# A change to a kernel

A Trainium2 kernel in raw Bass for eight cores. Each change is traced through the code before it is run; then its result is given, and at the end why.

## The inputs

From the reference program:

~~~python
D_MODEL = 1024
BATCH = 4
SEQ = 4096
DEPTH = 2
D_MIX = D_MODEL
N_MIXERS = 4
D_GROUP = D_MIX // N_MIXERS
HEADS_PER_MIXER = 4
HEAD_DIM = D_GROUP // HEADS_PER_MIXER
CHUNK = 128
CONF_KERNEL = 31
POOL_WINDOWS = (2, 4, 8, 16)
SHORT_KERNEL = 3
N_EXPERTS = 16
N_EXPERT_GROUPS = 4
EXPERTS_PER_GROUP = N_EXPERTS // N_EXPERT_GROUPS
TOP_K = 2
D_EXPERT = 512
D_IN_GMLP = 2 * D_GROUP
D_IN_CONF = 2 * D_GROUP
D_IN_POOL = D_GROUP
D_IN_SCONV = 3 * D_GROUP
D_IN = D_IN_GMLP + D_IN_CONF + D_IN_POOL + D_IN_SCONV
ALPHA = (2 * DEPTH) ** 0.25
BETA = (8 * DEPTH) ** -0.25
LN_EPS = 1e-5
RMS_EPS = 1e-6
kernel_name = "hybrid_gmlp_conformer_pool_shortconv_sharedrouter_moe"
def setup_inputs(seed: int = 0) -> dict:
    key = jax.random.key(seed)
    ks = jax.random.split(key, 24)
    L = DEPTH
    def nrm(k, shape, scale):
        return jax.random.normal(k, shape, jnp.float32) * scale
    return {
        "x": nrm(ks[0], (BATCH, SEQ, D_MODEL), 1.0),
        "w_in": nrm(ks[1], (L, D_MODEL, D_IN), D_MODEL ** -0.5),
        "gm_ln_g": 1.0 + nrm(ks[2], (L, D_GROUP), 0.02),
        "gm_ln_b": nrm(ks[3], (L, D_GROUP), 0.02),
        "gm_w_s": nrm(ks[4], (L, HEADS_PER_MIXER, CHUNK, CHUNK), CHUNK ** -0.5),
        "gm_b_s": 1.0 + nrm(ks[5], (L, HEADS_PER_MIXER, CHUNK), 0.02),
        "cf_dw_w": nrm(ks[6], (L, CONF_KERNEL, D_GROUP), CONF_KERNEL ** -0.5),
        "cf_dw_b": nrm(ks[7], (L, D_GROUP), 0.02),
        "cf_ln_g": 1.0 + nrm(ks[8], (L, D_GROUP), 0.02),
        "cf_ln_b": nrm(ks[9], (L, D_GROUP), 0.02),
        "cf_pw": nrm(ks[10], (L, D_GROUP, D_GROUP), D_GROUP ** -0.5),
        "pool_w": nrm(ks[11], (L, len(POOL_WINDOWS), HEAD_DIM, HEAD_DIM), HEAD_DIM ** -0.5),
        "pool_scale": 1.0 + nrm(ks[12], (L, D_GROUP), 0.02),
        "sc_w": nrm(ks[13], (L, SHORT_KERNEL, D_GROUP), SHORT_KERNEL ** -0.5),
        "mix_norm_g": 1.0 + nrm(ks[14], (L, D_MIX), 0.02),
        "w_o": nrm(ks[15], (L, D_MIX, D_MODEL), BETA * D_MIX ** -0.5),
        "ln1_g": 1.0 + nrm(ks[16], (L, D_MODEL), 0.02),
        "ln1_b": nrm(ks[17], (L, D_MODEL), 0.02),
        "router_w": nrm(ks[18], (D_MODEL, N_EXPERTS), D_MODEL ** -0.5),
        "router_b": nrm(ks[19], (N_EXPERTS,), 0.01),
        "exp_w_gate": nrm(ks[20], (L, N_EXPERTS, D_MODEL, D_EXPERT), D_MODEL ** -0.5),
        "exp_w_up": nrm(ks[21], (L, N_EXPERTS, D_MODEL, D_EXPERT), D_MODEL ** -0.5),
        "exp_w_down": nrm(ks[22], (L, N_EXPERTS, D_EXPERT, D_MODEL), BETA * D_EXPERT ** -0.5),
        "ln2_g": 1.0 + nrm(ks[23], (L, D_MODEL), 0.02),
        "ln2_b": nrm(jax.random.fold_in(ks[23], 1), (L, D_MODEL), 0.02),
    }
~~~

## The kernel

This version passes the check below. Parts that the changes do not touch are left out, as marked.

~~~python
from contextlib import ExitStack
import numpy as np
import concourse.bass as bass
import concourse.mybir as mybir
from concourse.bass_utils import run_bass_kernel_spmd
F32 = mybir.dt.float32
BF16 = mybir.dt.bfloat16
I32 = mybir.dt.int32
U32 = mybir.dt.uint32
ALU = mybir.AluOpType
AF = mybir.ActivationFunctionType
AX = mybir.AxisListType
_DSZ = {F32: 4, BF16: 2, I32: 4, U32: 4}
L = 2
D = 1024
NCORES = 8
SEQ = 4096
TM = 2048
HALO = 128
T = TM + HALO
NT = T // 128
NE = 16
DE = 512
NB = 512
ALPHA = float((2 * L) ** 0.25)
LN_EPS = 1e-5
RMS_EPS = 1e-6
BLOCKS = [(0, 128), (128, 512), (640, 512), (1152, 512), (1664, 384), (2048, 128)]
XW = D + 4
NQ = 24
# ... lines 31 to 33 left out
NROWS = TRASH0 + 128
NPP = 90
PP_DW = 0
PP_DWB = 62
PP_CLG = 64
PP_CLB = 66
PP_PSC = 68
PP_SCW = 70
PP_MG = 76
PP_BS = 82
PP_PG = 86
PAIRS = [(0, 1), (1, 2), (2, 3), (0, 2), (1, 3), (0, 3)]
# ... lines 46 to 48 left out
        def even(t):
            a, b, c = sorted(t)
            return b - a == c - b
        def perms(xs):
            if not xs:
                yield []
            for i in range(len(xs)):
                for rest in perms(xs[:i] + xs[i + 1:]):
                    yield [xs[i]] + rest
# ... lines 58 to 62 left out
POSA, POSB = _pair_positions()
PRE = (0, 1, 2, 5, 7, 9, 11, 13)
TICKS = 38
NPOS = 14
class Buf:
    def __init__(self, handle, dtype, whole):
        self.h = handle
        self.dtype = dtype
        self.whole = whole
        self.entries = {}
# ... lines 73 to 89 left out
    def __init__(self, pool):
        self.pool = pool
        self.seq = None
        self.first = None
        self.last = None
        self.slot = None
        self.left = 0
        self.hist = {}
    def __call__(self, f0=0, f1=None, p0=0, p1=None, fn=None, dt=None):
        pl = self.pool
        if f1 is None:
            f1 = pl.F
        if p1 is None:
            p1 = pl.P
        assert 0 <= f0 < f1 <= pl.F and 0 <= p0 < p1 <= pl.P, (pl.name, f0, f1, p0, p1)
        return Ref(self, p0, p1, f0, f1, fn)
class Ref:
    __slots__ = ("tile", "p0", "p1", "f0", "f1", "fn")
    def __init__(self, tile, p0, p1, f0, f1, fn):
        self.tile = tile
        self.p0 = p0
        self.p1 = p1
        self.f0 = f0
        self.f1 = f1
        self.fn = fn
    def v(self, fn):
        g = self.fn
        return Ref(self.tile, self.p0, self.p1, self.f0, self.f1, fn if g is None else (lambda ap: fn(g(ap))))
    @property
    def box(self):
        t = self.tile.pool
        if t.whole:
            return (0, t.P, 0, t.F * t.esz)
        return (self.p0, self.p1, self.f0 * t.esz, self.f1 * t.esz)
    @property
    def n(self):
        return self.f1 - self.f0
    @property
    def buf(self):
        return self.tile.pool.slots[self.tile.slot]
    @property
    def ap(self):
        a = self.buf.h[self.p0:self.p1, self.f0:self.f1]
        return a if self.fn is None else self.fn(a)
def _ov(a, b):
    return a[0] < b[1] and b[0] < a[1] and a[2] < b[3] and b[2] < a[3]
def _cov(o, i):
    return o[0] <= i[0] and i[1] <= o[1] and o[2] <= i[2] and i[3] <= o[3]
class Op:
    __slots__ = ("E", "fn", "w", "r", "dur", "idx", "npred", "succ", "ready", "kind", "nbytes", "newt", "tiles", "tab",
                 "end", "prio", "engs", "deps", "sk", "val", "lag")
class Eng:
    def __init__(self, name, eng):
        self.name = name
        self.e = eng
        self.ticket = 0
        self.seen = {}
LAT = 0.14
DMA_BW = {"sp": 0.26e6, "pool": 0.34e6}
DMA_LAT = 2.0
class Prog:
    def __init__(self, nc, st):
        self.nc = nc
        self.st = st
# ... lines 154 to 159 left out
        self.ops = []
        self.sems = {}
        for E in self.engs:
            self.sems[E.name] = st.enter_context(nc.semaphore("t_" + E.name))
# ... lines 164 to 166 left out
        for E, n in ((self.sp, 24), (self.pool, 24)):
            for k in range(n):
                key = "d_%s%d" % (E.name, k)
                self.sems[key] = st.enter_context(nc.semaphore(key))
# ... lines 171 to 175 left out
    def sbpool(self, name, n, F, dt=F32, P=128):
        p = Pool(name, P, F, dt)
        for k in range(n):
            h = self.st.enter_context(self.nc.sbuf_tensor("s_%s%d" % (name, k), [P, F], dt))
            p.slots.append(Buf(h, dt, False))
        p.free = [(0.0, k) for k in range(n)]
        return p
    def sb(self, name, F, dt=F32, P=128):
        return Tile(self.sbpool(name, 1, F, dt, P))
    def dram(self, name, parts):
        p = Pool(name, 1, parts, F32)
        p.slots.append(Buf(None, F32, False))
        p.free = [(0.0, 0)]
        return Tile(p)
    def add(self, E, fn, w=(), r=(), dur=0.1, kind="c", nbytes=0, tab=None, deps=()):
        o = Op()
        o.E = E
        o.fn = fn
# ... lines 194 to 206 left out
        o.lag = 0.0
# ... lines 208 to 267 left out
    def schedule(self):
# ... lines 269 to 279 left out
        while len(order) < n:
# ... lines 281 to 316 left out
            E = o.E
# ... lines 318 to 379 left out
    def stuck(self, ready):
        out = []
        for E in self.engs:
            for o in sorted(ready[E.name], key=lambda o: o.prio)[:2]:
                out.append((E.name, o.idx, [(t.pool.name, t.seq, t.pool.next_seq, len(t.pool.free)) for t in o.tiles
                                            if t.slot is None]))
        return out
    def region(self, fn, w, r, engs, dur=0.4, E=None):
        o = self.add(E or self.dve, fn, w, r, dur, "r")
        o.engs = engs
        return o
    def _wait(self, E, sk, val):
        if E.seen.get(sk, 0) >= val:
            return
        E.e.wait_ge(self.sems[sk], val)
        E.seen[sk] = val
    def emit(self, order):
        for o in order:
            E = o.E
# ... lines 399 to 423 left out
                def wait(engs=o.engs, need=need):
                    for e in engs:
                        for sk, val in need.items():
                            if e.seen.get(sk, 0) < val:
                                e.e.wait_ge(self.sems[sk], val)
# ... lines 429 to 454 left out
def build(n_layers=L, stop=None):
    nc = bass.Bass("TRN2", target_bir_lowering=False)
    def din(name, shape):
        return nc.dram_tensor(name, list(shape), F32, kind="ExternalInput").ap()
# ... lines 459 to 474 left out
    xs_d = nc.dram_tensor("xs_rows", [NROWS, XW], F32).ap()
    x1_d = nc.dram_tensor("x1_rows", [T, D], F32).ap()
    bw_d = nc.dram_tensor("bw", [L, NE, 3, 128, 4096], BF16).ap()
    out_d = nc.dram_tensor("out", [TM, D], F32, kind="ExternalOutput").ap()
    with ExitStack() as st:
        pg = Prog(nc, st)
        PE, ACT, DVE, POOL, SP = pg.pe, pg.act, pg.dve, pg.pool, pg.sp
        KP = pg.sbpool("k", 11, 4096, BF16)
        XP = pg.sbpool("x", 9, XW)
        FP = pg.sbpool("f", 15, 544)
        HP = pg.sbpool("h", 4, 544, BF16)
        BP = pg.sbpool("b", 2, 1024, BF16)
        TP = pg.sbpool("t", 1, 1024, BF16)
        XO = pg.sbpool("xo", 1, XW)
        GO = pg.sbpool("go", 1, 32)
        CHP = pg.sbpool("ch", 2, 64, BF16)
        GP = pg.sbpool("g", 5, 256)
        GB = pg.sbpool("gb", 2, 256, BF16)
        SMP = pg.sbpool("sm", 10, 32)
        LP = pg.sbpool("lp", 1, 2048)
        RP = pg.sbpool("r", 6, 96)
        RBP = pg.sbpool("rb", 2, 112, BF16)
        PSP = Pool("ps", 128, 512, F32, True)
        PSP.names = []
        for k in range(8):
            h = st.enter_context(nc.psum_tensor("ps%d" % k, [128, 512], F32))
            PSP.slots.append(Buf(h, F32, True))
        PSP.free = [(0.0, k) for k in range(8)]
        IXP = pg.sbpool("ix", 2, 32, U32)
        YP = pg.sbpool("y", 2, 2048, BF16)
        OUTD = pg.dram("outd", 40)
        XSD = pg.dram("xsd", 32)
        SOD = pg.dram("sod", 40)
        ZD = pg.dram("zd", 32)
        BWD = [pg.dram("bwd%d" % l, NE * 3) for l in range(L)]
        cst = pg.sb("cst", 352)
        hm = pg.sb("hm", 2)
        rbb = pg.sb("rbb", NE)
        identb = pg.sb("identb", 128, BF16)
        uppb = pg.sb("uppb", 128, BF16)
        onesb = pg.sb("onesb", 128, BF16)
# ... lines 516 to 524 left out
        cntp = pg.sbpool("cnt", 2, NQ)
        gcntp = pg.sbpool("gcnt", 2, 4)
        spm = pg.sb("spm", NT)
        ovi = pg.sbpool("ovi", L, 4, I32)
        nspi = pg.sbpool("nspi", L, 1, I32)
        iota17 = pg.sb("iota17", NT)
        mark = st.enter_context(nc.sbuf_tensor("s_mark", [1, 60 * L], BF16))
        marks = [0]
        rgi = pg.sb("rgi", 32, I32)
        slotf = pg.sb("slotf", NT)
        sloti = pg.sb("sloti", NT, I32)
        tokf = pg.sb("tokf", NQ)
        toki = pg.sb("toki", NQ, I32)
# ... lines 538 to 548 left out
        def bank():
            return Tile(PSP)
        def b16(t, f0, f1):
            return t().v(lambda ap: ap.bitcast(BF16)[:, f0:f1])
        def cols(dst):
            return dst.n
        def mm(out, lhsT, rhs, start, stop, n=None, f32=False):
            n = n or rhs.n
            d = max(n, 200) / 2.2e3 * (4 if f32 else 1)
            pg.add(PE, lambda e: e.matmul(out.ap, lhsT.ap, rhs.ap, start=start, stop=stop), [out], [lhsT, rhs], d)
        def tr(out, in_):
            pg.add(PE, lambda e: e.transpose(out=out.ap, in_=in_.ap, identity=identb().ap), [out], [in_, identb()], 0.106)
        TABS = {AF.Ln: "le", AF.Exp: "le", AF.Silu: "si"}
        def act(out, in_, func, bias=None, scale=None, n=None):
            kw = {}
            if bias is not None:
                kw["bias"] = bias
            if scale is not None:
                kw["scale"] = scale
            rr = [in_] + [a for a in (bias, scale) if isinstance(a, Ref)]
            n = n or in_.n
            d = 0.2 + n * 0.00084 + 0.09 * (len(rr) - 1)
            pg.add(ACT, lambda e: e.activation(out=out.ap, in_=in_.ap, func=func,
                                               **{k: (a.ap if isinstance(a, Ref) else a) for k, a in kw.items()}),
                   [out], rr, d, tab=TABS.get(func))
        def val(s):
            return s.ap if isinstance(s, Ref) else s
        def dd(E, n, two):
            if E is POOL:
                return 0.15 + n * (0.0022 if two else 0.0013)
            return 0.13 + n * 0.0011
        def tt(E, out, a, b, op, n=None):
            pg.add(E, lambda e: e.tensor_tensor(out=out.ap, in0=a.ap, in1=b.ap, op=op), [out], [a, b],
                   dd(E, n or out.n, True))
        def ts(E, out, a, s1, op0, s2=None, op1=None, n=None):
            rr = [a] + [s for s in (s1, s2) if isinstance(s, Ref)]
            if op1 is None:
                fn = lambda e: e.tensor_scalar(out=out.ap, in0=a.ap, scalar1=val(s1), scalar2=None, op0=op0)
            else:
                fn = lambda e: e.tensor_scalar(out=out.ap, in0=a.ap, scalar1=val(s1), scalar2=val(s2), op0=op0, op1=op1)
            pg.add(E, fn, [out], rr, dd(E, n or out.n, False))
        def stt(out, a, s, b, op0, op1, n=None):
            rr = [a, b] + ([s] if isinstance(s, Ref) else [])
            pg.add(DVE, lambda e: e.scalar_tensor_tensor(out=out.ap, in0=a.ap, scalar=val(s), in1=b.ap, op0=op0, op1=op1),
                   [out], rr, dd(DVE, n or out.n, True) + 0.05)
        def cpy(E, out, in_, n=None):
            n = n or out.n
            if E is ACT:
                pg.add(E, lambda e: e.copy(out=out.ap, in_=in_.ap), [out], [in_], 0.2 + n * 0.00084)
            else:
                pg.add(E, lambda e: e.tensor_copy(out=out.ap, in_=in_.ap), [out], [in_], dd(E, n, False))
        def mset(E, out, v):
            pg.add(E, lambda e: e.memset(out.ap, v), [out], [], 0.1 + out.n * 0.001)
        def dma(E, out, in_, w, r, nbytes, deps=()):
            pg.add(E, lambda e: e.dma_start(out=val(out), in_=val(in_)), w, r, 1.0 if E is POOL else 0.08, "d", nbytes, deps=deps)
        def bns(out, in_, n=None):
            pg.add(DVE, lambda e: e.bn_stats(out=out.ap, in_=in_.ap), [out], [in_], 0.1 + (n or in_.n) * 0.00115)
        def bna(out, in_):
            pg.add(DVE, lambda e: e.bn_aggr(out=out.ap, in_=in_.ap), [out], [in_], 0.13)
        def rsum(out, in_, n):
            pg.add(DVE, lambda e: e.reduce_sum(out=out.ap, in_=in_.ap, axis=AX.X), [out], [in_], 0.07 + n * 0.00108)
        def rsq(out, in_, eps, scale=None):
            act(out, in_, AF.Ln, bias=eps, scale=scale)
            act(out, out, AF.Exp, scale=-0.5)
# ... lines 613 to 643 left out
        def newk():
            inuse[0] += 1
            return Tile(KP)
        def landed(k):
            return k is None or k in (copied[:-4] if ahead else copied)
        def drop(n, most=11):
            inuse[0] -= n
            while stream and stream[0] is not None and inuse[0] < most and landed(stream[0][0]):
                stream.pop(0)[1]()
        def halves(ap):
            return ap.rearrange("p (c n) -> p c n", c=2)
        def want_w_in(l, lw):
            lw.win = [None] * 4
            def piece(c):
                t = newk()
                dma(POOL, t().v(halves), halves(w_in_d[l, c]), [t()], [], 128 * 4096 * 4)
                t.load = pg.ops[-1]
                lw.win[c] = t
            for c in range(4):
                stream.append((None, lambda c=c: piece(c)))
        def want_w_o(l, lw):
            lw.wo = [None] * 2
            def piece(c):
                t = newk()
                dma(POOL, t().v(halves), halves(w_o_d[l, c]), [t()], lw.after, 128 * 4096 * 4, deps=lw.odeps)
                t.load = pg.ops[-1]
                lw.wo[c] = t
            for c in range(2):
                stream.append((None, lambda c=c: piece(c)))
        def expert_src(l, e, k):
            if k < 2:
                return halves, (wg_d, wu_d)[k][l, e].rearrange("(p c k) n -> p c (k n)", c=2, k=4)
            return halves, halves(wd_d[l, e])
        def copy_ahead(l, e, k):
            deps = pg.ops[-1:] + made[-3:-2]
            if l == 0:
                deps = deps + zeroed
            copied.append((l, e, k))
            v, src = expert_src(l, e, k)
            dma(POOL, v(bw_d[l, e, k]), src, [BWD[l](e * 3 + k, e * 3 + k + 1)], [], 128 * 4096 * 6, deps=deps)
            made.append(pg.ops[-1])
# ... lines 685 to 687 left out
        def tick(l):
            ticks[0] += 1
            while ahead and (3 * len(PRE) - len(ahead)) * TICKS < ticks[0] * 3 * len(PRE):
                copy_ahead(l, *ahead.pop(0))
        def want_expert(l, lw, e):
            lw.ex[e] = [None] * 3
            def piece(k):
                t = newk()
                if e in PRE:
                    b_ = BWD[l](e * 3 + k, e * 3 + k + 1)
                    dma(SP, t(), bw_d[l, e, k], [t()], [b_], 128 * 4096 * 2)
                else:
                    v, src = expert_src(l, e, k)
                    dma(POOL, t().v(v), src, [t()], lw.after, 128 * 4096 * 4)
                lw.ex[e][k] = t
            for k in range(3):
                stream.append(((l, e, k) if e in PRE else None, lambda k=k: piece(k)))
        def load_params(l, lw, deps=()):
# ... lines 706 to 724 left out
        def load_lnp(l, which, after=()):
            t = Tile(LP)
            dma(SP, t(), lnp_d[l, :, which * 2048:(which + 1) * 2048], [t()], list(after), 128 * 8192)
            return t
        def load_diag(lw):
            lw.dg = [newk(), newk()]
            for j in range(2):
                for k in range(31):
                    c = PP_DW + j * 31 + k
                    o = lw.dg[j](k * 128, (k + 1) * 128)
                    if k % 2:
                        ts(POOL, o, identb(), lw.pp(c, c + 1), ALU.mult, 0.0, ALU.add)
                    else:
                        act(o, identb(), AF.Identity, scale=lw.pp(c, c + 1))
        rsem = [st.enter_context(nc.semaphore("rg%d" % k)) for k in range(17)]
        for a, c in zip(rsem, rsem[1:]):
            assert c.num == a.num + 1
        rswd = [st.enter_context(nc.semaphore("rw%d" % k)) for k in range(L)]
        osem = [[st.enter_context(nc.semaphore("og%d_%d" % (g, k))) for k in range(5)] for g in range(4 * L)]
        regs = [nc.alloc_registers("og%d" % k) for k in range(5)]
        ENGN = [E.name for E in pg.engs]
        def done(E=DVE):
            marks[0] += 1
            o = mark[0:1, marks[0] - 1:marks[0]]
            if E is ACT:
                return nc.scalar.copy(out=o, in_=onesb(0, 1, 0, 1).ap)
            return E.e.memset(o, 0.0)
        class Chain:
            def __init__(self, sems):
                self.sems = sems
                self.keys = [PE, ACT, DVE, "load", "store"]
                self.count = [0] * 5
                self.seen = {}
                self.hist = {}
            def wait(self, E, k):
                if k >= 0 and self.seen.get((E.name, k), 0) < self.count[k]:
                    E.e.wait_ge(self.sems[k], self.count[k])
                    self.seen[(E.name, k)] = self.count[k]
            def do(self, E, fn, w, r, d=None):
                need = {}
                for lst, wr in ((r, False), (w, True)):
                    for t in lst:
                        for (k, kw), v in self.hist.setdefault(id(t), {}).items():
                            if (wr or kw or t.pool.whole) and not (E is PE and self.keys[k] is PE):
                                need[k] = max(need.get(k, 0), v)
                for k, v in need.items():
                    if self.seen.get((E.name, k), 0) < v:
                        E.e.wait_ge(self.sems[k], v)
                        self.seen[(E.name, k)] = v
                k = self.keys.index(d or E)
                self.count[k] += 16 if d else 1
                ins = fn(E.e)
                ins.then_inc(self.sems[k], 16 if d else 1)
                for t in r:
                    self.hist[id(t)][(k, False)] = self.count[k]
                for t in w:
                    self.hist[id(t)] = {(k, True): self.count[k]}
        class Steps:
            def __init__(self):
                self.count = {}
                self.seen = {}
                self.hist = {}
                self.nd = 0
            def sem(self, k):
                if k in ENGN:
                    return rsem[ENGN.index(k)]
                return rsem[5 + k[1]]
            def wait(self, E, k, v):
                if self.seen.get((E.name, k), 0) < v:
                    E.e.wait_ge(self.sem(k), v)
                    self.seen[(E.name, k)] = v
            def do(self, E, fn, w, r, d=False):
                need = {}
                for lst, wr in ((r, False), (w, True)):
                    for t in lst:
                        t = t.tile if isinstance(t, Ref) else t
                        for (k, kw), v in self.hist.setdefault(id(t), {}).items():
                            if wr or kw or t.pool.whole:
                                need[k] = max(need.get(k, 0), v)
                for k, v in need.items():
                    if E is not PE or k != "pe":
                        self.wait(E, k, v)
                ins = fn(E.e)
                if d:
                    k = ("h", self.nd)
                    self.nd += 1
                    n = 16
                else:
                    k, n = E.name, 1
                self.count[k] = self.count.get(k, 0) + n
                ins.then_inc(self.sem(k), n)
                for t in r:
                    t = t.tile if isinstance(t, Ref) else t
                    self.hist[id(t)][(k, False)] = self.count[k]
                for t in w:
                    t = t.tile if isinstance(t, Ref) else t
                    self.hist[id(t)] = {(k, True): self.count[k]}
            def end(self, engs=None):
                engs = engs or pg.engs
                for E in engs:
                    for k, v in self.count.items():
                        self.wait(E, k, v)
                nc.multi_engine_barrier([E.e.engine for E in engs], sems_to_clear=range(rsem[0].num, rsem[-1].num + 1))
        def spill_region(l, lw):
# ... lines 829 to 845 left out
            def body(wait):
                nc.regs_load(regs[4], nsp(0, 1, 0, 1).ap)
                with nc.If_cmp(regs[4], 0, "IS_GT"):
                    wait()
                    S = Steps()
                    S.do(DVE, lambda e: e.memset(off.ap, 0.0), [rt], [])
                    S.end()
                    with nc.Fori(0, T, 128) as i:
                        tile_body(i)
                    for t in range(NT):
                        store_body(t)
                return done()
            def pick(V, src, dst):
                V(lambda e: e.tensor_scalar(out=s2(8, 24).ap, in0=c16.ap, scalar1=ctr.ap, scalar2=None, op0=ALU.is_equal), [s2], [rt])
                V(lambda e: e.tensor_tensor(out=s2(8, 24).ap, in0=s2(8, 24).ap, in1=src.ap, op=ALU.mult), [s2], [s2, rt])
                V(lambda e: e.reduce_sum(out=dst.ap, in_=s2(8, 24).ap, axis=AX.X), [s2], [s2])
            def tile_body(i):
                S = Steps()
                S.do(SP, lambda e: e.dma_start(out=x().ap, in_=xs_d[bass.ds(i + SPILL0, 128), :]), [x], [], True)
                gt, t1 = rt(0, 16), rt(16, 40)
                V = lambda fn, w_, r_: S.do(DVE, fn, w_, r_)
# ... lines 867 to 891 left out
                with nc.Fori(0, NE) as ex:
# ... lines 893 to 897 left out
                    S = Steps()
                    V = lambda fn, w_, r_: S.do(DVE, fn, w_, r_)
# ... lines 900 to 903 left out
                S = Steps()
                V = lambda fn, w_, r_: S.do(DVE, fn, w_, r_)
# ... lines 906 to 917 left out
            def store_body(t):
                S = Steps()
                S.do(SP, lambda e: e.dma_start(out=x().ap, in_=xs_d[SPILL0 + t * 128:SPILL0 + (t + 1) * 128, :]), [x], [], True)
                V = lambda fn, w_, r_: S.do(DVE, fn, w_, r_)
# ... lines 922 to 926 left out
                for k, v in S.count.items():
                    S.wait(POOL, k, v)
                scatter_dma(l, x(0, D), rgi(16, 17))(POOL.e).then_inc(rswd[l], 16)
                for E in pg.engs:
                    E.e.wait_ge(rswd[l], 16 * (t + 1))
                S.end()
            def expert_body(ex, gt):
                S = Steps()
                V = lambda fn, w_, r_: S.do(DVE, fn, w_, r_)
                def load(t, src_of):
                    for c in range(2):
                        sf_ = stg[c]
                        i_ = sf_().ap.bitcast(F32)
                        src, dst = src_of(c, i_)
                        S.do(SP, lambda e, src=src, dst=dst: e.dma_start(out=dst, in_=src), [sf_], [], True)
                        o = t(c * 2048, (c + 1) * 2048)
                        if c:
                            S.do(ACT, lambda e, o=o, i_=i_: e.copy(out=o.ap, in_=i_), [t], [sf_])
                        else:
                            V(lambda e, o=o, i_=i_: e.tensor_copy(out=o.ap, in_=i_), [t], [sf_])
# ... lines 947 to 956 left out
                S.do(ACT, lambda e: e.activation(out=sg(0, 512).ap, in_=b0().ap, func=AF.Silu), [sg], [b0])
                V(lambda e: e.tensor_tensor(out=hT(0, 512).ap, in0=sg(0, 512).ap, in1=b1().ap, op=ALU.mult), [hT], [sg, b1])
                load(kd, lambda c, dst: (wd_d[l][bass.ds(ex, 1), :, c * 2048:(c + 1) * 2048].rearrange("o p f -> p (o f)"), dst))
                for nh, bk in ((0, b2), (1, b3)):
                    for fc in range(4):
                        S.do(PE, lambda e, bk=bk, nh=nh, fc=fc: e.matmul(
                            bk().ap, hT(fc * 128, fc * 128 + 128).ap, kd(fc * 1024 + nh * 512, fc * 1024 + nh * 512 + 512).ap,
                            start=fc == 0, stop=fc == 3), [bk], [hT, kd])
                    V(lambda e, bk=bk, nh=nh: e.scalar_tensor_tensor(
                        out=x(nh * 512, nh * 512 + 512).ap, in0=bk().ap, scalar=s2(4, 5).ap, in1=x(nh * 512, nh * 512 + 512).ap,
                        op0=ALU.mult, op1=ALU.add), [x], [bk, s2, x])
                S.end()
            pg.region(body, w, r, pg.engs, 1.0)
        def group_overflow(l, lw, g):
            C = Chain(osem[l * 4 + g])
            xo, to, go = Tile(XO), Tile(TP), Tile(GO)
            hts = {}
            def part(fn, w, r, engs, E):
                def body(wait):
                    with nc.If_cmp(regs[g], 0, "IS_GT"):
                        wait()
                        fn()
                    return done(E)
                pg.region(body, [t() for t in w], r, engs, 0.25, E)
            def load():
                def fn():
                    C.do(SP, lambda e: e.dma_start(out=xo().ap, in_=xs_d[OV0 + g * 128:OV0 + (g + 1) * 128, :]), [xo], [], "load")
                part(fn, [xo], [XSD(), ZD()], [SP, POOL], POOL)
                pg.ops[-1].lag = 8.0
            def turn():
                xb, pt = Tile(BP), bank()
                def fn():
                    C.do(ACT, lambda e: e.activation(out=xb().ap, in_=xo(0, D).ap, func=AF.Identity, scale=1.0 / ALPHA), [xb], [xo])
                part(fn, [xb], [xo(), XSD()], [ACT], ACT)
                def fn2():
                    for kc in range(8):
                        C.do(PE, lambda e, kc=kc: e.transpose(
                            out=b16(pt, kc * 128, (kc + 1) * 128).ap,
                            in_=xb().ap.rearrange("p (m k) -> p k m", k=8)[:, kc, :], identity=identb().ap), [pt], [xb])
                    C.do(ACT, lambda e: e.copy(out=to().ap, in_=b16(pt, 0, 1024).ap), [to], [pt])
                part(fn2, [pt, to], [xb(), identb()], [PE, ACT], ACT)
            def up(e4, w):
                wg, wu, _ = w
                b0, b1, sg = bank(), bank(), Tile(FP)
                hT = hts[e4] = Tile(YP)
                def fn():
                    V = lambda f, w_, r_: C.do(DVE, f, w_, r_)
                    if e4 == 0:
                        V(lambda e: e.tensor_scalar(out=go(8, 14).ap, in0=cst(300 + 6 * g, 306 + 6 * g).ap,
                                                    scalar1=xo(D + 3, D + 4).ap, scalar2=None, op0=ALU.is_equal), [go], [xo])
                        V(lambda e: e.memset(go(0, 4).ap, 0.0), [go], [])
                        for k, (a, c) in enumerate(PAIRS):
                            for ee, m in ((a, D), (c, D + 1)):
                                V(lambda e, ee=ee, m=m, k=k: e.scalar_tensor_tensor(
                                    out=go(ee, ee + 1).ap, in0=go(8 + k, 9 + k).ap, scalar=xo(m, m + 1).ap,
                                    in1=go(ee, ee + 1).ap, op0=ALU.mult, op1=ALU.add), [go], [xo, go])
                    for bk, t in ((b0, wg), (b1, wu)):
                        for fc in range(4):
                            for kc in range(8):
                                C.do(PE, lambda e, bk=bk, t=t, fc=fc, kc=kc: e.matmul(
                                    bk(fc * 128, fc * 128 + 128).ap, t(kc * 512 + fc * 128, kc * 512 + fc * 128 + 128).ap,
                                    to(kc * 128, kc * 128 + 128).ap, start=kc == 0, stop=kc == 7), [bk], [to])
                    C.do(ACT, lambda e: e.activation(out=sg(0, 512).ap, in_=b0().ap, func=AF.Silu), [sg], [b0])
                    V(lambda e: e.tensor_tensor(out=hT(0, 512).ap, in0=sg(0, 512).ap, in1=b1().ap, op=ALU.mult), [hT], [sg, b1])
                part(fn, [b0, b1, sg, hT] + ([go] if e4 == 0 else []), [wg(), wu(), to(), cst(), xo()], [PE, ACT, DVE], DVE)
            def down(e4, w):
                wd = w[2]
                hT = hts[e4]
                b0, b1 = bank(), bank()
                def fn():
                    for nh, bk in ((0, b0), (1, b1)):
                        for fc in range(4):
                            C.do(PE, lambda e, bk=bk, nh=nh, fc=fc: e.matmul(
                                bk().ap, hT(fc * 128, fc * 128 + 128).ap,
                                wd(fc * 1024 + nh * 512, fc * 1024 + nh * 512 + 512).ap,
                                start=fc == 0, stop=fc == 3), [bk], [hT])
                        C.do(DVE, lambda e, bk=bk, nh=nh: e.scalar_tensor_tensor(
                            out=xo(nh * 512, nh * 512 + 512).ap, in0=bk().ap, scalar=go(e4, e4 + 1).ap,
                            in1=xo(nh * 512, nh * 512 + 512).ap, op0=ALU.mult, op1=ALU.add), [xo], [bk, go, xo])
                part(fn, [b0, b1, xo], [wd(), hT(), go()], [PE, DVE], DVE)
            def store():
                def fn():
                    V = lambda f, w_, r_: C.do(DVE, f, w_, r_)
                    for c in range(2):
                        V(lambda e, c=c: e.bn_stats(out=go(8 + c * 6, 14 + c * 6).ap, in_=xo(c * 512, (c + 1) * 512).ap), [go], [xo])
                    V(lambda e: e.bn_aggr(out=go(20, 22).ap, in_=go(8, 20).ap), [go], [go])
                    C.do(ACT, lambda e: e.activation(out=go(23, 24).ap, in_=go(21, 22).ap, func=AF.Ln, bias=epsl().ap), [go], [go])
                    C.do(ACT, lambda e: e.activation(out=go(23, 24).ap, in_=go(23, 24).ap, func=AF.Exp, scale=-0.5), [go], [go])
                    V(lambda e: e.scalar_tensor_tensor(out=xo(0, D).ap, in0=xo(0, D).ap, scalar=go(20, 21).ap,
                                                       in1=lw.ln2(0, D).ap, op0=ALU.subtract, op1=ALU.mult), [xo], [xo, go])
                    V(lambda e: e.scalar_tensor_tensor(out=xo(0, D).ap, in0=xo(0, D).ap, scalar=go(23, 24).ap,
                                                       in1=lw.ln2(D, 2 * D).ap, op0=ALU.mult, op1=ALU.add), [xo], [xo, go])
                    V(lambda e: e.tensor_tensor(out=go(24, 25).ap, in0=lw.gcn(g, g + 1).ap, in1=iota_p.ap, op=ALU.is_gt), [go], [])
                    V(lambda e: e.scalar_tensor_tensor(out=go(25, 26).ap, in0=xo(D + 2, D + 3).ap, scalar=-60000.0,
                                                       in1=go(24, 25).ap, op0=ALU.add, op1=ALU.mult), [go], [xo, go])
                    V(lambda e: e.tensor_scalar(out=go(25, 26).ap, in0=go(25, 26).ap,
                                                scalar1=60000.0 + (0 if l == L - 1 else HALO), scalar2=None, op0=ALU.add), [go], [go])
                    V(lambda e: e.tensor_copy(out=go(26, 27).ap.bitcast(I32), in_=go(25, 26).ap), [go], [go])
                    C.do(POOL, scatter_dma(l, xo(0, D), go(26, 27).v(lambda ap: ap.bitcast(I32))), [], [xo, go], "store")
                    C.wait(POOL, 4)
                w = [xo, go]
                def body(wait):
                    with nc.If_cmp(regs[g], 0, "IS_GT"):
                        wait()
                        fn()
                    return done(POOL)
                pg.region(body, [xo(), go(), (OUTD if l == L - 1 else SOD)(24 + g, 25 + g)],
                          [cst(), epsl(), lw.ln2(), lw.gcn(), ZD()], [DVE, ACT, POOL], 0.25, POOL)
            return load, turn, up, down, store
        def load_counts(l, lw):
            gi = lw.gi
            engs = pg.engs
            def body(wait):
                wait()
                for g in range(4):
                    nc.regs_load(regs[g], gi(g, g + 1, 0, 1).ap)
                return done()
            pg.region(body, [], [gi()], engs)
        def load_x(l, i, deps):
            x = Tile(XP)
            if l == 0:
                dma(SP, x(0, D), x_d[i * 128:(i + 1) * 128, :], [x(0, D)], [], 128 * 4096, deps=deps)
            else:
                dma(SP, x(0, D), x1_d[i * 128:(i + 1) * 128, :], [x(0, D)], [SOD(), ZD()], 128 * 4096)
            return x
        def make_xT(l, b, xs):
            t0, nb = BLOCKS[b]
            xT = newk()
            for r, x in enumerate(xs):
                xb = Tile(BP)
                cpy(ACT, xb(), x(0, D))
                pt = bank()
                for kc in range(8):
                    tr(b16(pt, kc * 128, (kc + 1) * 128), xb().v(lambda ap, kc=kc: ap.rearrange("p (m k) -> p k m", k=8)[:, kc, :]))
                dst = xT(0, 8 * nb).v(lambda ap, r=r: ap.rearrange("p (k t) -> p k t", k=8)[:, :, r * 128:(r + 1) * 128])
                cpy(ACT, dst, b16(pt, 0, 1024).v(lambda ap: ap.rearrange("p (k t) -> p k t", k=8)), n=1024)
            return xT
        def win(lw, kc, c0, c1):
            t = lw.win[c0 // 512]
            c = c0 % 512
            return t(kc * 512 + c, kc * 512 + c + (c1 - c0))
        def zmm(lw, bk, xT, nb, col0):
            for kc in range(8):
                mm(bk(0, nb), win(lw, kc, col0, col0 + 128), xT(kc * nb, (kc + 1) * nb), kc == 0, kc == 7)
# ... lines 1101 to 1135 left out
        def rms_group(lw, yf, nb, gcol, y, c0, sqscale=None):
            p = bank()
            for j in range(2):
                sq = Tile(FP)
                act(sq(0, nb), yf[j], AF.Square, scale=sqscale[j] if sqscale else None)
                mm(p(0, nb), ones(), sq(0, nb), j == 0, j == 1, f32=True)
            ve = Tile(FP)
            rsq(ve(0, nb), p(0, nb), epsr(), scale=1.0 / 256.0)
            for j in range(2):
                stt(y((c0 + j) * nb, (c0 + j + 1) * nb), yf[j], lw.pp(gcol + j, gcol + j + 1), ve(0, nb), ALU.mult, ALU.mult)
# ... lines 1146 to 1209 left out
        def P_section(lw, xT, nb, st_, y, first, state_only):
# ... lines 1211 to 1227 left out
            for j in range(2):
                z = zs[j]
                X = Tile(FP)
                Y = Tile(FP)
# ... lines 1232 to 1281 left out
        def ln_row(x, s, p):
            h = x(0, D)
            stt(h, h, s(12, 13), p(0, D), ALU.subtract, ALU.mult)
            stt(h, h, s(15, 16), p(D, 2 * D), ALU.mult, ALU.add)
        def ln_stats(x, s):
            for c in range(2):
                bns(s(c * 6, c * 6 + 6), x(c * 512, (c + 1) * 512))
            bna(s(12, 14), s(0, 12))
        def O_tile(lw, nb, r, ys, x):
            c0 = r * 128
            for nh in range(2):
                p = bank()
                for n, kc in enumerate((0, 1, 4, 5, 6, 7, 2, 3)):
                    y = ys[kc // 4]
                    k = kc % 4
                    mm(p(), y(k * nb + c0, k * nb + c0 + 128),
                       lw.wo[kc // 4]((kc % 4) * 1024 + nh * 512, (kc % 4) * 1024 + (nh + 1) * 512), n == 0, n == 7)
                h = x(nh * 512, (nh + 1) * 512)
                stt(h, h, ALPHA, p(), ALU.mult, ALU.add)
# ... lines 1301 to 1426 left out
        def load_pair(q):
            x = Tile(XP)
            dma(SP, x(), xs_d[q * 128:(q + 1) * 128, :], [x()], [XSD(), ZD()], 128 * XW * 4)
            return x
        def scatter_dma(l, x, ii):
            d_, n = (out_d, TM) if l == L - 1 else (x1_d, T)
            return lambda e: e.indirect_dma_start(
                out=d_[:, :], out_offset=bass.IndirectOffsetOnAxis(ap=ii.ap, axis=0), in_=x.ap, in_offset=None,
                bounds_check=bound[n], oob_is_err=False)
        def scatter_out(l, x, ii, w):
            pg.add(POOL, scatter_dma(l, x, ii), [w], [x, ii, ZD()], 1.2, "d", 128 * 4096)
        def moe_layer(l, lw, nx, more):
            last = l == L - 1
            xst = [newk() for _ in range(4)]
            def prep(g, ks, tiles):
                pos = POSA if g % 2 == 0 else POSB
                for k in ks:
                    x = load_pair(g * 6 + k)
                    xb = Tile(BP)
                    act(xb(), x(0, D), AF.Identity, scale=1.0 / ALPHA)
                    pt = bank()
                    for kc in range(8):
                        tr(b16(pt, kc * 128, (kc + 1) * 128),
                           xb().v(lambda ap, kc=kc: ap.rearrange("p (m k) -> p k m", k=8)[:, kc, :]))
                    for c in range(4):
                        cpy(ACT if k % 2 else DVE, xst[c](pos[k] * 256, pos[k] * 256 + 256), b16(pt, c * 256, c * 256 + 256), n=256)
                    tiles[k] = x
            def expert(g, e4, tiles, w, between):
                pos = POSA if g % 2 == 0 else POSB
                mine = sorted((pos[k], k) for k, pr in enumerate(PAIRS) if e4 in pr)
                p0 = mine[0][0]
                step = mine[1][0] - p0
                wg, wu, wd = w
                hT = Tile(YP)
                for fc in range(4):
                    pgt = bank()
                    put = bank()
                    for (bk, ww) in ((pgt, wg), (put, wu)):
                        for kc in range(8):
                            rhs_all = xst[kc // 2]
                            o = bk(0, 384)
                            lt = ww(kc * 512 + fc * 128, kc * 512 + fc * 128 + 128)
                            rv = rhs_all(0, NPOS * 256).v(lambda ap, kc=kc: ap.rearrange("p (s k t) -> p s k t", k=2, t=128)
                                                         [:, p0:p0 + 2 * step + 1:step, kc % 2, :])
                            reads = [rhs_all(a * 256 + (kc % 2) * 128, a * 256 + (kc % 2) * 128 + 128) for a, _ in mine]
                            pg.add(PE, lambda en, o=o, lt=lt, rv=rv, kc=kc: en.matmul(
                                o.v(lambda ap: ap.rearrange("p (s t) -> p s t", t=128)).ap, lt.ap, rv.ap,
                                start=kc == 0, stop=kc == 7), [o], [lt] + reads, 384 / 2.2e3)
                    sg = Tile(FP)
                    act(sg(0, 384), pgt(0, 384), AF.Silu)
                    tt(DVE, hT(fc * 384, fc * 384 + 384), sg(0, 384), put(0, 384), ALU.mult)
                between()
                for n, (_, k) in enumerate(mine):
                    x = tiles[k]
                    gc = D + (0 if PAIRS[k][0] == e4 else 1)
                    for nh in range(2):
                        py = bank()
                        for fc in range(4):
                            mm(py(), hT(fc * 384 + n * 128, fc * 384 + n * 128 + 128),
                               wd(fc * 1024 + nh * 512, fc * 1024 + nh * 512 + 512), fc == 0, fc == 3)
                        h = x(nh * 512, (nh + 1) * 512)
                        stt(h, py(), x(gc, gc + 1), h, ALU.mult, ALU.add)
            def finish(g, ks, tiles):
                n = len(ks)
                vv = Tile(SMP)
                s = [Tile(SMP) for _ in ks]
                for j, k in enumerate(ks):
                    ln_stats(tiles[k], s[j])
                    cpy(DVE, vv(j, j + 1), s[j](13, 14))
                rsq(vv(8, 8 + n), vv(0, n), epsl())
                for j, k in enumerate(ks):
                    x = tiles[k]
                    q = g * 6 + k
                    cpy(DVE, s[j](15, 16), vv(8 + j, 9 + j))
# ... lines 1501 to 1506 left out
            load_counts(l, lw)
            nxt = {}
            prep(0, (0, 3, 5, 1, 4, 2), nxt)
            for g in range(4):
                cur = nxt
                nxt = {}
                o_load, o_turn, o_up, o_down, o_store = group_overflow(l, lw, g)
                o_load()
                for e4 in range(4):
                    w = lw.ex[g * 4 + e4]
                    assert None not in w
                    if e4 == 0:
                        o_turn()
                    expert(g, e4, cur, w, lambda: o_up(e4, w))
                    o_down(e4, w)
                    if e4 == 3:
                        o_store()
                    drop(3)
                    if e4 == 2:
                        finish(g, (0, 3, 1), cur)
                        if g < 3:
                            prep(g + 1, (0, 3, 5), nxt)
                    if g == 0 and e4 == 3:
                        more()
                if g < 3:
                    finish(g, (2, 4, 5), cur)
                    prep(g + 1, (1, 4, 2), nxt)
                else:
                    for k in (2, 4, 5):
                        finish(g, (k,), cur)
            drop(4)
            after = pg.ops[-1:]
            spill_region(l, lw)
            if stream:
# ... lines 1541 to 1630 left out
        def YV(t, off):
            return lambda a, c: t(off + a, off + c)
        dma(POOL, rwb(), rw_d.rearrange("(p k) n -> p (k n)", k=8), [rwb()], [], 128 * 512)
        lws = [W() for _ in range(L)]
        for l, lw in enumerate(lws):
# ... lines 1636 to 1644 left out
        for l, lw in enumerate(lws):
            nx = lws[l + 1] if l + 1 < L else None
            mixer_layer(l, lw)
            def more(l=l, nx=nx):
                if nx is not None:
                    load_params(l + 1, nx, pg.ops[-1:])
# ... lines 1651 to 1659 left out
_CACHE = {}
def _host_consts(half):
    cst = np.zeros((128, 352), np.float32)
# ... lines 1663 to 1737 left out
        cst, hm = _host_consts(half)
# ... lines 1739 to 1750 left out
~~~

## The check

Each version is built for the chip and then run in the instruction-level simulator with its race detector on. The run must end, and the outputs must be finite and agree with the reference within bounds. A version can fail by a data race, a semaphore race, a deadlock, NaN or inf, wrong values, a read of memory that it has not written, or a refusal by the build. The simulator fills memory that was never written with NaN and refuses most reads of bytes that still belong to an earlier tile. The race detector takes semaphore waits and drains, with what follows from them, as order. Queue order serves between TensorE's matmuls and transposes, except in the row-tile case below; on another engine it does not order a compute instruction's write after an earlier compute instruction's read, whatever the distance. It also counts as data races, when nothing orders them, two engines on one PSUM bank and 32-partition quadrant, reads included; two matmuls from different row tiles of one tiling mode into one bank and quadrant; and two Pool instructions in which different Q7 cores both read or both write the same 16 partitions, the cores being counted from each operand's start partition. A wait on an engine's compute instruction covers its earlier compute instructions. Most reads of SBUF or PSUM bytes last written under another tensor's name are refused, padding included.

## Change 1, to the kernel above

~~~diff
--- before.py
+++ after.py
@@ -744,6 +744,8 @@
         regs = [nc.alloc_registers("og%d" % k) for k in range(5)]
         ENGN = [E.name for E in pg.engs]
         def done(E=DVE):
+            if E is SP or E is PE:
+                return E.e.nop()
             marks[0] += 1
             o = mark[0:1, marks[0] - 1:marks[0]]
             if E is ACT:
@@ -981,44 +983,54 @@
             def load():
                 def fn():
                     C.do(SP, lambda e: e.dma_start(out=xo().ap, in_=xs_d[OV0 + g * 128:OV0 + (g + 1) * 128, :]), [xo], [], "load")
-                part(fn, [xo], [XSD(), ZD()], [SP, POOL], POOL)
+                part(fn, [xo], [XSD(), ZD()], [SP], SP)
                 pg.ops[-1].lag = 8.0
-            def turn():
-                xb, pt = Tile(BP), bank()
+            flat = {}
+            def cast():
+                xb = flat[0] = Tile(BP)
                 def fn():
-                    C.do(ACT, lambda e: e.activation(out=xb().ap, in_=xo(0, D).ap, func=AF.Identity, scale=1.0 / ALPHA), [xb], [xo])
-                part(fn, [xb], [xo(), XSD()], [ACT], ACT)
-                def fn2():
+                    V = lambda f, w_, r_: C.do(DVE, f, w_, r_)
+                    V(lambda e: e.tensor_scalar(out=xb().ap, in0=xo(0, D).ap, scalar1=1.0 / ALPHA, scalar2=None,
+                                                op0=ALU.mult), [xb], [xo])
+                    V(lambda e: e.tensor_scalar(out=go(8, 14).ap, in0=cst(300 + 6 * g, 306 + 6 * g).ap,
+                                                scalar1=xo(D + 3, D + 4).ap, scalar2=None, op0=ALU.is_equal), [go], [xo])
+                    V(lambda e: e.memset(go(0, 4).ap, 0.0), [go], [])
+                    for k, (a, c) in enumerate(PAIRS):
+                        for ee, m in ((a, D), (c, D + 1)):
+                            V(lambda e, ee=ee, m=m, k=k: e.scalar_tensor_tensor(
+                                out=go(ee, ee + 1).ap, in0=go(8 + k, 9 + k).ap, scalar=xo(m, m + 1).ap,
+                                in1=go(ee, ee + 1).ap, op0=ALU.mult, op1=ALU.add), [go], [xo, go])
+                part(fn, [xb, go], [xo(), XSD(), cst()], [DVE], DVE)
+            def flip():
+                xb, pt = flat[0], bank()
+                def fn():
                     for kc in range(8):
                         C.do(PE, lambda e, kc=kc: e.transpose(
                             out=b16(pt, kc * 128, (kc + 1) * 128).ap,
                             in_=xb().ap.rearrange("p (m k) -> p k m", k=8)[:, kc, :], identity=identb().ap), [pt], [xb])
-                    C.do(ACT, lambda e: e.copy(out=to().ap, in_=b16(pt, 0, 1024).ap), [to], [pt])
-                part(fn2, [pt, to], [xb(), identb()], [PE, ACT], ACT)
+                part(fn, [pt], [xb(), identb()], [PE], PE)
+                pg.ops[-1].lag = 1.5
+                def fn2():
+                    C.do(DVE, lambda e: e.tensor_copy(out=to().ap, in_=b16(pt, 0, 1024).ap), [to], [pt])
+                part(fn2, [to], [pt(), xb()], [DVE], DVE)
             def up(e4, w):
                 wg, wu, _ = w
                 b0, b1, sg = bank(), bank(), Tile(FP)
                 hT = hts[e4] = Tile(YP)
                 def fn():
-                    V = lambda f, w_, r_: C.do(DVE, f, w_, r_)
-                    if e4 == 0:
-                        V(lambda e: e.tensor_scalar(out=go(8, 14).ap, in0=cst(300 + 6 * g, 306 + 6 * g).ap,
-                                                    scalar1=xo(D + 3, D + 4).ap, scalar2=None, op0=ALU.is_equal), [go], [xo])
-                        V(lambda e: e.memset(go(0, 4).ap, 0.0), [go], [])
-                        for k, (a, c) in enumerate(PAIRS):
-                            for ee, m in ((a, D), (c, D + 1)):
-                                V(lambda e, ee=ee, m=m, k=k: e.scalar_tensor_tensor(
-                                    out=go(ee, ee + 1).ap, in0=go(8 + k, 9 + k).ap, scalar=xo(m, m + 1).ap,
-                                    in1=go(ee, ee + 1).ap, op0=ALU.mult, op1=ALU.add), [go], [xo, go])
                     for bk, t in ((b0, wg), (b1, wu)):
                         for fc in range(4):
                             for kc in range(8):
                                 C.do(PE, lambda e, bk=bk, t=t, fc=fc, kc=kc: e.matmul(
                                     bk(fc * 128, fc * 128 + 128).ap, t(kc * 512 + fc * 128, kc * 512 + fc * 128 + 128).ap,
                                     to(kc * 128, kc * 128 + 128).ap, start=kc == 0, stop=kc == 7), [bk], [to])
+                part(fn, [b0, b1], [wg(), wu(), to()], [PE], PE)
+                pg.ops[-1].lag = 4.0
+                def fn2():
                     C.do(ACT, lambda e: e.activation(out=sg(0, 512).ap, in_=b0().ap, func=AF.Silu), [sg], [b0])
-                    V(lambda e: e.tensor_tensor(out=hT(0, 512).ap, in0=sg(0, 512).ap, in1=b1().ap, op=ALU.mult), [hT], [sg, b1])
-                part(fn, [b0, b1, sg, hT] + ([go] if e4 == 0 else []), [wg(), wu(), to(), cst(), xo()], [PE, ACT, DVE], DVE)
+                    C.do(DVE, lambda e: e.tensor_tensor(out=hT(0, 512).ap, in0=sg(0, 512).ap, in1=b1().ap, op=ALU.mult),
+                         [hT], [sg, b1])
+                part(fn2, [sg, hT], [b0(), b1(), wg(), wu(), to()], [ACT, DVE], DVE)
             def down(e4, w):
                 wd = w[2]
                 hT = hts[e4]
@@ -1030,10 +1042,14 @@
                                 bk().ap, hT(fc * 128, fc * 128 + 128).ap,
                                 wd(fc * 1024 + nh * 512, fc * 1024 + nh * 512 + 512).ap,
                                 start=fc == 0, stop=fc == 3), [bk], [hT])
+                part(fn, [b0, b1], [wd(), hT()], [PE], PE)
+                pg.ops[-1].lag = 2.0
+                def fn2():
+                    for nh, bk in ((0, b0), (1, b1)):
                         C.do(DVE, lambda e, bk=bk, nh=nh: e.scalar_tensor_tensor(
                             out=xo(nh * 512, nh * 512 + 512).ap, in0=bk().ap, scalar=go(e4, e4 + 1).ap,
                             in1=xo(nh * 512, nh * 512 + 512).ap, op0=ALU.mult, op1=ALU.add), [xo], [bk, go, xo])
-                part(fn, [b0, b1, xo], [wd(), hT(), go()], [PE, DVE], DVE)
+                part(fn2, [xo], [b0(), b1(), wd(), hT(), go()], [DVE], DVE)
             def store():
                 def fn():
                     V = lambda f, w_, r_: C.do(DVE, f, w_, r_)
@@ -1062,7 +1078,7 @@
                     return done(POOL)
                 pg.region(body, [xo(), go(), (OUTD if l == L - 1 else SOD)(24 + g, 25 + g)],
                           [cst(), epsl(), lw.ln2(), lw.gcn(), ZD()], [DVE, ACT, POOL], 0.25, POOL)
-            return load, turn, up, down, store
+            return load, cast, flip, up, down, store
         def load_counts(l, lw):
             gi = lw.gi
             engs = pg.engs
@@ -1451,7 +1467,7 @@
                     for c in range(4):
                         cpy(ACT if k % 2 else DVE, xst[c](pos[k] * 256, pos[k] * 256 + 256), b16(pt, c * 256, c * 256 + 256), n=256)
                     tiles[k] = x
-            def expert(g, e4, tiles, w, between):
+            def expert(g, e4, tiles, w, between, inside):
                 pos = POSA if g % 2 == 0 else POSB
                 mine = sorted((pos[k], k) for k, pr in enumerate(PAIRS) if e4 in pr)
                 p0 = mine[0][0]
@@ -1475,6 +1491,8 @@
                     sg = Tile(FP)
                     act(sg(0, 384), pgt(0, 384), AF.Silu)
                     tt(DVE, hT(fc * 384, fc * 384 + 384), sg(0, 384), put(0, 384), ALU.mult)
+                    if fc == 1 and inside:
+                        inside()
                 between()
                 for n, (_, k) in enumerate(mine):
                     x = tiles[k]
@@ -1510,14 +1528,14 @@
             for g in range(4):
                 cur = nxt
                 nxt = {}
-                o_load, o_turn, o_up, o_down, o_store = group_overflow(l, lw, g)
+                o_load, o_cast, o_flip, o_up, o_down, o_store = group_overflow(l, lw, g)
                 o_load()
                 for e4 in range(4):
                     w = lw.ex[g * 4 + e4]
                     assert None not in w
                     if e4 == 0:
-                        o_turn()
-                    expert(g, e4, cur, w, lambda: o_up(e4, w))
+                        o_cast()
+                    expert(g, e4, cur, w, lambda: o_up(e4, w), o_flip if e4 == 0 else None)
                     o_down(e4, w)
                     if e4 == 3:
                         o_store()
~~~

### Trace

1. Hunks, in order.
- `done`: for SP or PE it returns `E.e.nop()` and takes no `mark` column.
- `load`: engines `[SP, POOL]` with `done(POOL)` become `[SP]` with `done(SP)`; touches `xo` and chain semaphore 3 ("load").
- `cast`: DVE writes `xb` (BP) and `go(0,4)`, `go(8,14)`, moved out of `up`.
- `flip`: a PE-only region writes bank `pt`; a DVE region copies `pt` to `to` (TP).
- `up`: a PE region writes `b0`, `b1`; an ACT and DVE region writes `sg`, `hT`.
- `down`: a PE region writes `b0`, `b1`; a DVE region updates `xo`.
- `return`, `expert`, `moe_layer`: `o_flip` runs after `fc == 1` of expert 0; `o_cast` replaces `o_turn`.

Left out: `add`, `schedule`, most of `emit`, `link`, `place`, `router`. The uses of `lag`, of a region's returned instruction and the size of `regs[g]` are not printed.

2. Two ordering layers. Inside the `If_cmp`, `Chain.do` waits on `osem[l*4+g][k]`. Outside, `body` ends with `return done(E)`, the only instruction that runs on both branches. `wait()` covers only `o.engs`. The region's completion can only ride on that returned instruction.

The Trainium skill, page "PSUM — Partial Sum Buffer", states that a nop runs on the sequencer, which waits only for dispatch of earlier instructions. An increment on a trailing nop is therefore no completion signal. Question for each PE or SP region: does anything outside depend on the nop alone?

3. Marks. `mark` has 120 columns.
- Old count per group: load 1, turn 2, up 4, down 4, store 1, total 12.
- New count per group: load 0, cast 1, flip 1, up 4, down 4, store 1, total 11.
- Per layer: 44 plus `load_counts` and spill, 46; 92 in all, within 120.

4. Chain run by hand for a taken group.
- load: sem3 reaches 16.
- cast: the first DVE op reads `xo` and waits sem3 >= 16. It has 1 + 1 + 1 + 12 = 15 ops, each waiting on its predecessor through `go`, so sem2 = 15.
- flip: transposes read `xb` and wait sem2 >= 1; sem0 goes 1..8. The DVE copy reads `pt` and waits sem0 >= 8; sem2 = 16.
- up, e4 = 0: matmuls wait sem2 >= 16. `b0` ends at sem0 = 40, `b1` at 72. Silu waits 40; the product waits sem1 >= 1 and sem0 >= 72.
- down, e4 = 0: `b0` ends at 76, `b1` at 80. The DVE ops wait those values.
- e4 = 3: PE ends at 8 + 4·72 = 296.

Each PSUM read waits on an increment attached to the matmul by `ins.then_inc`, so these reads are ordered.

5. Tiles that the PE regions read, and their reuse.
- `xb`: also listed in `part(fn2, [to], [pt(), xb()], [DVE], DVE)`.
- `wg`, `wu`, `to`: listed in `[b0(), b1(), wg(), wu(), to()]`.
- `wd`, `hT`: listed in `[b0(), b1(), wd(), hT(), go()]`.

Each second region ends in a DVE `memset`. The check says a wait on an engine's compute instruction covers its earlier compute instructions. The earlier DVE op waited for the last matmul (8, 72, 80), so a slot's next writer is ordered through the DVE mark. These added reads close the nop gap on the taken branch.

6. Silu on ACT in `up` `fn2`, with `done(DVE)`. The product waits sem1, so the DVE mark follows the ACT read of `b0` and the write of `sg`. ACT reads `b0` and DVE reads `b1`, different banks. ACT may read `b0` while PE writes `b1`, also a different bank.

7. Skipped branch. Previously the engine that gave the mark skipped `wait()` as well, so marks already carried no inherited order. Question: does a slot lose ordering to its earlier users?
- `b0` as written by the PE region depends on the earlier tile's readers, waited only inside the `If`.
- On a skip the next real matmul into that bank needs order after those readers. Whether `emit` keeps such entries is not printed.
- On the printed lines, the last user of each bank is still a DVE mark, for `up` and `down` as before. For `pt` it moves from ACT to DVE.
- If only last marks counted, an earlier ACT reader of the bank is no longer covered by an ACT mark for `pt`. `up` had that same shape with `done(DVE)` on banks read by Silu, so the cover cannot come from the mark's engine alone. This narrows the question without closing it; the deciding lines are unseen.

8. `load` on SP with a nop. The DMA writes `xo`; its readers wait sem3 through the chain, as in step 4. The old POOL `memset` did not wait for the DMA either, since `fn` has no `C.wait`, so the mark never meant "landed". The removed wait is POOL's `wait()` in this region. POOL's later work, the scatter, waits on `[xo, go]` through the chain and `wait()` in `store`. The previous group's scatter is covered by `C.wait(POOL, 4)` before `done(POOL)`, which SP's `wait()` takes before overwriting `xo`.

9. `go` moved to `cast`. It is written there by `is_equal` and `memset` before its first read in `down`. `cast` lists `go` as written, so it waits for the previous `store` mark. The read `xo(0, D)` by DVE comes before the `down` writes through `hist[xo]`. A fp32 to bf16 `tensor_scalar` in SBUF and a bf16 PSUM read by DVE of 1024 elements at offset 0 are legal operands; the `prep` copies read PSUM the same way.

10. Slots and deadlock.
- BP has 2 slots. `xb` now lives from `cast` until `flip` `fn2`, after `fc == 1`. No other BP tile is created between them in program order; for `g < 3` the next are in `prep` at e4 = 2.
- PSUM: `pt` is taken after two `fc` trips whose banks are read by Silu and the product. `up` and `down` hold 2 banks each out of 8.
- YP: the expert's `hT` and `hts[e4]` use 2 slots, as before.
- Every chain wait points to an earlier op, in the same region or in an earlier region that shares a tile with the waiting region: `xo`, `xb`, `pt`, `to`, `b0`/`b1`, `hT`, `go`. All run under the same `regs[g]`, so both sides are taken or skipped together. No cycle appears.

11. Semaphore meaning of the nop. PE's ticket `t_pe` is raised by matmuls on completion and now by a nop at dispatch. Question: can a wait be met by the wrong increment? Suppose a main matmul owns ticket n and the nop owns n+1.
- By the warning cited in step 2, the nop can fire while that matmul is in flight, so a wait `>= n` could pass early.
- On a skipped branch nothing stands between that matmul and the nop. On a taken branch the region's own matmuls are also still in flight.
- The check, however, states that queue order serves between TensorE's matmuls and transposes, except in the row-tile case, and that a wait on an engine's compute instruction covers its earlier compute instructions. Under that rule the PE ticket sequence stays ordered.
- For SP, DMAs use the `d_sp` semaphores, and the nop is the only printed instruction that could raise `t_sp`.

12. Weighing. No printed line gives a certain fault. The chain orders the taken accesses of a group's regions against each other, and the widened read lists route slot release through DVE marks. The riskiest new access is the next write to `wg`, `wu`, `wd`, `xb` or a bank after a PE region that ends in a nop; the `fn2` read lists close it, for example `part(fn2, [sg, hT], [b0(), b1(), wg(), wu(), to()], [ACT, DVE], DVE)`. Possible faults remain: first an early `t_pe` increment from the nop, seen as a semaphore or data race (step 11), then the skip-path cover of step 7. The forecast is a pass, with moderate confidence.

Verdict before the run: it passes the check (chance of passing: 60 in 100).

### Result

The version failed with a semaphore race.

~~~text
SemaphoreRace: PE (I-5763) increments semaphore 100:t_pe from 2089 to 2090 and is not ordered after DVE (I-5672)'s wait for it >= 2081, which can be met by PE (I-5660) (incremented it to 2074), PE (I-5661) (incremented it to 2075), PE (I-5662) (incremented it to 2076), PE (I-5663) (incremented it to 2077), PE (I-5664) (incremented it to 2078), PE (I-5665) (incremented it to 2079), PE (I-5666) (incremented it to 2080), PE (I-5667) (incremented it to 2081) and also by PE (I-5660) (incremented it to 2074), PE (I-5661) (incremented it to 2075), PE (I-5662) (incremented it to 2076), PE (I-5663) (incremented it to 2077), PE (I-5664) (incremented it to 2078), PE (I-5665) (incremented it to 2079), PE (I-5666) (incremented it to 2080) and this update: on hardware the wait may pass after either.
~~~

## Trying a fix

Step 11 found it. PE (I-5763), likely the `nop` of `done(PE)`, raises `t_pe` to 2090 unordered after increments 2074 to 2081, which DVE (I-5672) counts. The repair tried here is a mark that follows every earlier PE completion on both branches: a drain. SP's mark shares that line.

~~~diff
--- before.py
+++ after.py
@@ -746,5 +746,5 @@
         def done(E=DVE):
             if E is SP or E is PE:
-                return E.e.nop()
+                return E.e.drain()
             marks[0] += 1
             o = mark[0:1, marks[0] - 1:marks[0]]
~~~

A drain completes only after the earlier matmuls of PE, so the mark's increment is ordered after the increments that any earlier wait counted, on the taken and the skipped branch. No wait value, mark column or tile changes. The drain sits outside the `If_cmp` and waits for no other engine, so it adds no cycle. The remaining risks are the call form of `drain` with an attached increment, and the skip-path cover of step 7, which the first fault may have hidden. Chance of passing: 76 in 100.

The patched version passed the check.

The run bears out that the `nop` marks brought the semaphore race; the patched version was not run on a chip. The patch cures the fault: the increment now follows TensorE's earlier completions on both branches. Later TensorE work stands behind each such drain, skipped regions included. The lines of `emit` that attach the increment to the returned instruction are not printed; that they do so is inferred from the message and from this pass. SP's `nop` became a drain too, and no run tested that part alone or showed a fault in it.

## Why change 1 failed

The deciding rule is the one that step 2 takes from the Trainium skill, page "PSUM — Partial Sum Buffer". The same page gives the cure: a drain waits for the engine to go fully idle, so an increment placed on it follows the matmuls. Such an increment is safe because it is ordered after the increments that the wait counted.

With the nop, seven of the eight counted increments give 2080, and the nop's own makes up the count while the eighth instruction is unfinished. A chip would be exposed too: DVE could read, likely from a PSUM bank, while TensorE still writes it (not run).

Before the change `done` had no nop: its marks were an ACT copy or a `memset`, and no printed region ended in a mark on TensorE. The skip-path shape of step 7 remains in the patched version, and the check reports nothing there.

The trace in hindsight. Step 11 stated the mechanism, "a wait `>= n` could pass early", then dismissed it: "Under that rule the PE ticket sequence stays ordered." It let a nop count as a TensorE instruction for queue order, although step 2 had cited that it runs on the sequencer. Step 12 ranked this fault first among the possible ones and still forecast a pass.

Step 11 also considered only adjacent tickets, n and n+1, while the message pairs tickets nine apart. Step 5's "close the nop gap" holds for slot release, not for waits on other tickets. In step 4, "each waiting on its predecessor through `go`" is false for `is_equal`, whose predecessor writes `xb`. The counts 11, 46, 92, 72, 80 and 296 are right.

To carry over. When a change puts an increment on a nop, list what else increments that semaphore. If engine instructions count on it at completion, the nop can meet a wait meant for an instruction still in flight, and not only the adjacent one, unless the nop is ordered after that wait or after the increments that the wait counts.
